# A change to a kernel

A Trainium2 kernel in raw Bass. Each change is traced through the code before it is run; then its result is given, and at the end why.

## The inputs

From the reference program:

~~~python
D_MODEL = 1024
BATCH = 1
SEQ = 1024
DEPTH = 2
DEC_BATCH = 8
DEC_SEQ = 16
PAST_LEN = 256
CHUNK = 64
N_EVEN = (DEPTH + 1) // 2
N_ODD = DEPTH // 2
EPS = 1e-6
F32 = jnp.float32
FOX_HEADS = 8
FOX_HEAD_DIM = 64
FOX_WIDTH = FOX_HEADS * FOX_HEAD_DIM
FOX_QBLOCK = 128
FOX_F_BIAS = 4.0
ML_HEADS = 4
ML_HEAD_DIM = 128
ML_WIDTH = ML_HEADS * ML_HEAD_DIM
ML_CONV = 4
ML_F_BIAS = 3.0
GLA_HEADS = 4
GLA_DK = 128
GLA_DV = 256
GLA_KW = GLA_HEADS * GLA_DK
GLA_VW = GLA_HEADS * GLA_DV
GLA_RANK = 16
GLA_TAU = 16.0
D_FF = 4 * D_MODEL
EVEN_SPLITS = (FOX_WIDTH, FOX_WIDTH, FOX_WIDTH, FOX_HEADS,
               2 * ML_WIDTH, ML_WIDTH, ML_WIDTH, ML_HEADS, ML_HEADS)
EVEN_IN = 3 * FOX_WIDTH + FOX_HEADS + 4 * ML_WIDTH + 2 * ML_HEADS
ODD_SPLITS = (GLA_KW, GLA_KW, GLA_VW, GLA_VW, GLA_RANK)
ODD_IN = 2 * GLA_KW + 2 * GLA_VW + GLA_RANK
kernel_name = "fox_mlstm_gla_streaming_step"
_drawn_inputs = setup_inputs
def setup_inputs(seed: int = 0) -> dict:
    key = jax.random.key(seed)
    ks = iter(jax.random.split(key, 32))
    def nrm(shape, scale=1.0):
        return jax.random.normal(next(ks), shape, F32) * scale
    D = D_MODEL
    return {
        "x_prompt": nrm((BATCH, SEQ, D)),
        "x_sample": nrm((DEC_BATCH, DEC_SEQ, D)),
        "cache_fox_k": nrm((N_EVEN, DEC_BATCH, PAST_LEN, FOX_HEADS, FOX_HEAD_DIM)),
        "cache_fox_v": nrm((N_EVEN, DEC_BATCH, PAST_LEN, FOX_HEADS, FOX_HEAD_DIM)),
        "cache_fox_logf": jax.nn.log_sigmoid(FOX_F_BIAS + nrm((N_EVEN, DEC_BATCH, PAST_LEN, FOX_HEADS))),
        "state_mlstm_c": nrm((N_EVEN, DEC_BATCH, ML_HEADS, ML_HEAD_DIM, ML_HEAD_DIM), 0.5),
        "state_mlstm_n": nrm((N_EVEN, DEC_BATCH, ML_HEADS, ML_HEAD_DIM), 0.5),
        "state_mlstm_m": nrm((N_EVEN, DEC_BATCH, ML_HEADS)),
        "state_mlstm_conv": nrm((N_EVEN, DEC_BATCH, ML_CONV - 1, 2 * ML_WIDTH)),
        "state_gla_s": nrm((N_ODD, DEC_BATCH, GLA_HEADS, GLA_DK, GLA_DV)),
        "norm_mix": 1.0 + nrm((DEPTH, D), 0.05),
        "norm_ffn": 1.0 + nrm((DEPTH, D), 0.05),
        "norm_final": 1.0 + nrm((D,), 0.05),
        "w_in_even": nrm((N_EVEN, D, EVEN_IN), D ** -0.5),
        "b_fox_f": FOX_F_BIAS + nrm((N_EVEN, FOX_HEADS), 0.5),
        "conv_w_ml": nrm((N_EVEN, ML_CONV, 2 * ML_WIDTH), ML_CONV ** -0.5),
        "conv_b_ml": nrm((N_EVEN, 2 * ML_WIDTH), 0.02),
        "b_ml_i": nrm((N_EVEN, ML_HEADS), 0.1),
        "b_ml_f": ML_F_BIAS + nrm((N_EVEN, ML_HEADS), 0.5),
        "g_ml": 1.0 + nrm((N_EVEN, ML_WIDTH), 0.05),
        "w_in_odd": nrm((N_ODD, D, ODD_IN), D ** -0.5),
        "w_gla_a2": nrm((N_ODD, GLA_RANK, GLA_KW), GLA_RANK ** -0.5),
        "b_gla_a": nrm((N_ODD, GLA_KW), 0.02),
        "g_gla": 1.0 + nrm((N_ODD, GLA_VW), 0.05),
        "w_out": nrm((DEPTH, D, D), D ** -0.5),
        "w_ff1": nrm((DEPTH, D, D_FF), D ** -0.5),
        "w_ff2": nrm((DEPTH, D_FF, D), D_FF ** -0.5),
    }
def setup_inputs(seed=0):
    import zlib
    import numpy as np
    out = dict(_drawn_inputs(seed))
    spreads = {}
    factors = {'cache_fox_logf': 2.783, 'b_gla_a': 5.824, 'g_gla': 3.23}
    for name, (base, spread) in spreads.items():
        noise = np.random.default_rng([zlib.crc32(name.encode()), seed]).standard_normal(out[name].shape)
        drawn = base * np.exp(spread * noise) if base else spread * noise
        out[name] = __import__('jax').numpy.asarray(drawn.astype(out[name].dtype))
    for name, factor in factors.items():
        out[name] = (out[name] * factor).astype(out[name].dtype)
    return out
~~~

## The kernel

This version passes the check below. Parts that the changes do not touch are left out, as marked.

~~~python
from contextlib import ExitStack
import numpy as np
import concourse.bass as bass
from concourse import mybir
F32 = mybir.dt.float32
F32R = mybir.dt.float32r
ALU = mybir.AluOpType
ACT = mybir.ActivationFunctionType
AX = mybir.AxisListType
P = 128
D = 1024
KC = D // P
SEQ, NSEQ, STEP, PAST = 1024, 8, 16, 256
T = SEQ + NSEQ * STEP
NT = T // P
PT = SEQ // P
GN = T // 3
FH, FD = 8, 64
MH, MD = 4, 128
# ... lines 20 to 22 left out
SLAB = 2048
# ... lines 24 to 36 left out
    same = (a // STEP) == (b // STEP)
# ... lines 38 to 48 left out
    sel = np.zeros((P, 8, P), np.float32)
# ... lines 50 to 68 left out
def streaming_step(nc, i, o, scratch, park_mo, park_mv, park_gv, park_cb):
    ctx = ExitStack()
    with ctx:
        def sb(name, shape):
            return ctx.enter_context(nc.sbuf_tensor(name, shape, F32))
        def sem(name):
            return ctx.enter_context(nc.semaphore(name))
# ... lines 76 to 85 left out
        lend = sb("lend", [P, 4 * SLAB])
        split = nc.alloc_sbuf_tensor_at("split", [P, 2, 2, SLAB], F32R, offset=at_split)
        masks = sb("masks", [P, C_N])
        sel = sb("sel", [P, 8, P])
        spare = sb("spare", [P, 2048])
        glrow = sb("glrow", [P, T])
# ... lines 92 to 96 left out
        ps = ctx.enter_context(nc.psum_tensor("ps", [P, 8, 512], F32))
# ... lines 98 to 102 left out
        def unit(k, n=4608, at=0):
            return span(k * UNIT + at, k * UNIT + at + n)
# ... lines 105 to 110 left out
        ident = mask(C_ID)
        convstate = few(KC * 27).rearrange("p (c n) -> p c n", c=KC)
# ... lines 113 to 121 left out
        pe_stage, act_stage, dve_stage, pool_stage = (sem(n) for n in ("pe_stage", "act_stage", "dve_stage", "pool_stage"))
# ... lines 123 to 127 left out
        gain_in = sem("gain_in")
        out_done = sem("out_done")
# ... lines 130 to 144 left out
            sem("s_" + n) for n in ("kt", "kts", "q", "s", "mx", "p", "pn", "pt", "pts", "o", "oev"))
        rows_in = [sem("rows_in0"), sem("rows_in1")]
# ... lines 147 to 154 stand in the diff
        norm_hi, mix_hi, mix_lo = sem("norm_hi"), sem("mix_hi"), sem("mix_lo")
        piece_out = [sem(f"piece_out{r}") for r in range(3)]
# ... lines 157 to 205 left out
        def enter(eng, stage):
            for s in (pe_stage, act_stage, dve_stage, pool_stage):
                eng.wait_ge(s, stage)
# ... lines 209 to 215 left out
        def tokens(k):
            return wide(k).rearrange("p (n d) -> p n d", n=NT)
# ... lines 218 to 224 left out
        MQ, MK, FK, FQ = fm(4), fm(5), fm(6), fm(7)
        FV, MO = tm(0, 512), fm(6)
        MV = unit(1, NT * MH * 129).rearrange("p (n h d) -> p n h d", n=NT, h=MH)
# ... lines 228 to 234 left out
        GQ, GKT, GG, GVT, CB = fm(6), fm(7), features(2), tokens(0), fm(4)
# ... lines 236 to 268 left out
        def scaled(dve, k, n):
# ... lines 270 to 274 left out
            dve.scalar_tensor_tensor(out=xs[:, n % 2], in0=x[:, n], scalar=rstd[:, n:n + 1], in1=gain_,
                                     op0=ALU.mult, op1=ALU.mult).then_inc(xs_ready, 1)
# ... lines 277 to 365 left out
        def as_groups(row):
            return row.rearrange("p (g t) -> p g t", g=3)
        def out_act(act, layer, sources, own):
            base = (OUT0, OUT1)[layer]
            if layer:
# ... lines 371 to 376 stand in the diff
                if n == 0:
                    hi_of(act, base + 1, free=True)
            for m in range(2, 5):
                hi_of(act, base + m)
            norm_tiles_act(act, 2 * layer + 1, own, w_add, 4 * NT * layer + 3 * NT)
# ... lines 382 to 388 stand in the diff
                pe.wait_ge(lo_ready, s + 1)
                for n in range(NT):
                    j = c * NT + n
                    if c == 0:
                        pe.wait_ge(mix_lo, NT * layer + n + 1)
# ... lines 394 to 404 stand in the diff
                    dve.wait_ge(x_in[j // 3], x_count(j // 3, 2, layer))
                xx = x[:, j % NT, (j // NT) * COLS:(j // NT + 1) * COLS]
                dve.tensor_tensor(xx, xx, ps[:, j % 4, 0:COLS], ALU.add).then_inc(w_add, 1)
            for n in range(NT):
                t = slice(n * P, (n + 1) * P)
                dve.wait_ge(mix_hi, NT * layer + n + 1)
                for c, src in enumerate(sources):
                    last = dve.tensor_tensor(part(4)[:, 4 * c:4 * c + 4, t], src[:, :, t],
                                             part(0)[:, 4 * c:4 * c + 4, t], ALU.subtract)
# ... lines 414 to 421 stand in the diff
        YBANK = (6, 7, 3, 4, 5, 0, 1, 2)
        YLAG = 4
        HTMP_ = (spare[:, 0:T], glrow[:, :])
# ... lines 425 to 506 left out
        def mlp_dve(dve, layer, x, hid):
            def body(blk, last):
                for j in range(HC):
                    tmp = HTMP_[j % 2]
                    dve.wait_ge(ff_relu, blk * HC + (layer * FF // P + j + 1))
                    dve.tensor_tensor(tmp, tmp, tmp, ALU.mult).then_inc(ff_sq, 1)
                    dve.wait_ge(ff_hi, blk * HC + (layer * FF // P + j + 1))
                    dve.tensor_tensor(hid[1][:, j], tmp, hid[0][:, j], ALU.subtract).then_inc(ff_lo, 1)
                def add(j, bank):
# ... lines 516 to 518 left out
                    dve.tensor_tensor(xx, xx, ps[:, bank, :], ALU.add).then_inc(ff_add, 1)
# ... lines 520 to 527 left out
            def final_tiles(add):
                for n in range(NT + 1):
# ... lines 530 to 539 left out
                    dve.scalar_tensor_tensor(out=unit(0, D, (m % 4) * D), in0=x[:, m], scalar=rstd[:, m:m + 1],
                                             in1=norm_parts(4)[2], op0=ALU.mult, op1=ALU.mult).then_inc(y_ready, 1)
# ... lines 542 to 554 left out
        SSQ, DEN, HSC = (few(NT * MH).rearrange("p (n h) -> p n h", n=NT) for _ in range(3))
# ... lines 556 to 569 left out
        def take(n):
            place[0] += n
            return span(place[0] - n, place[0])
# ... lines 573 to 576 left out
        QB = [take(640) for _ in range(2)]
        LOG_F = [take(384).rearrange("p (j r) -> p j r", j=3) for _ in range(2)]
        LNEW, SP, SPT_, PLF = take(128), take(384), take(384), take(128)
        SPT = SPT_.rearrange("p (j r) -> p j r", j=3)
        assert place[0] <= base2 + 2 * UNIT
        LATER = spare[:, 0:1152].rearrange("p (j k) -> p j k", j=3)
        place[0] = base2
        def take_heads(n):
            return [take(512).rearrange("p (h t) -> p h t", h=MH) for _ in range(n)]
        (WT,), GB, AT, QG, KW = (take_heads(n) for n in (1, 2, 2, 2, 2))
# ... lines 587 to 600 stand in the diff
        place[0] = 5 * UNIT
        LA = take(512).rearrange("p (h t) -> p h t", h=GH)
        QE = take(512).rearrange("p (h t) -> p h t", h=GH)
        KS2 = [take(512).rearrange("p (h t) -> p h t", h=GH) for _ in range(2)]
        DIFF = [take(512).rearrange("p (h t) -> p h t", h=GH) for _ in range(4)]
        assert place[0] <= 6 * UNIT
        KST = glrow[:, 512:1024].rearrange("p (h t) -> p h t", h=GH)
        SS = spare[:, 0:1024].rearrange("p (h v) -> p h v", h=GH)
        OO = spare[:, 1024:2048].rearrange("p (h v) -> p h v", h=GH)
# ... lines 610 to 651 left out
        def _(sp):
            def place_of(n, chunk):
                return raw[:, n % 2, :].rearrange("p (k n) -> p k n", n=chunk)
            def load(n, src):
                if n >= 2:
                    sp.wait_ge(lo_ready, n - 1)
# ... lines 658 to 662 left out
                else:
                    sp.dma_start(place_of(n, COLS), src).then_inc(raw_in[n % 2], 16)
            def tokens_in(x):
                for g in range(3):
# ... lines 667 to 669 left out
                    if g == 0:
                        sp.wait_ge(param_in, 16 * 6)
                sp.dma_start(x[:, PT], i["x_sample"].rearrange("b t d -> (b t) d")).then_inc(x_in[2], 16)
            sp.dma_start(masks[:, :], i["c_masks"]).then_inc(const_in, 16)
            tokens_in(tokens(4))
            for n, src in enumerate(first_slabs):
                load(n, src)
                if n == GATES0 + 4:
                    for t in range(NT):
                        sp.wait_ge(fkT_taken, t + 1)
                        dst = o["p_fox_k"][0, 0, t * P:(t + 1) * P].rearrange("t h d -> t (h d)") if t < PT \
                            else o["s_fox_k"][0].rearrange("b t h d -> (b t) (h d)")
                        sp.dma_start(dst, FKST).then_inc(fk_out, 16)
                if n == OUT0 + 1:
                    for stage in (pe_stage, act_stage, dve_stage, pool_stage):
                        sp.wait_ge(stage, S_FOX)
                    for r in range(3):
                        sp.wait_ge(piece_out[r], 16 * 2 * NT // 3)
                    rows = o["p_fox_v"][0, 0].rearrange("(n p) h d -> p n (h d)", p=P)
# ... lines 689 to 694 stand in the diff
                    tokens_in(tokens(2))
            def mlp(layer, base):
                w1 = i["w_ff1"][layer].rearrange("(k p) (b n) -> b p k n", p=P, n=COLS)
                w2 = i["w_ff2"][layer].rearrange("(b k p) n -> b p k n", p=P, k=HC)
                with sp.Fori(0, BLOCKS) as blk:
                    for j, w in ((0, w1), (1, w1), (2, w2), (3, w2)):
                        n = base + j
                        sp.wait_ge(lo_ready, blk * 4 + (n - 1))
                        src = w[bass.ds(blk * 2 + j, 1)] if j < 2 else w[bass.ds(blk, 1), :, :, (j - 2) * 512:(j - 1) * 512]
                        src = src.rearrange("o p k n -> (o p) k n")
                        sp.dma_start(place_of(n, COLS if j < 2 else 512), src).then_inc(raw_in[n % 2], 16)
            mlp(0, MLP0)
            for n, src in enumerate(odd_slabs):
                load(ODD + n, src)
                if ODD + n == OUT1 + 1:
                    for stage in (pe_stage, act_stage, dve_stage, pool_stage):
                        sp.wait_ge(stage, S_GLA)
                    for g, (c0, c1) in enumerate(((0, P), (P, 3 * P), (3 * P, T))):
                        sp.dma_start(CB[:, :, c0:c1], park_cb[:, :, c0:c1]).then_inc(cb_back[g], 16)
                        sp.dma_start(GVT[:, 3 * g:3 * g + 3], park_gv[3 * g * P:(3 * g + 3) * P].rearrange("(n p) d -> p n d", p=P)
                                     ).then_inc(gv_back[g], 16)
                    for stage in (pe_stage, act_stage, dve_stage, pool_stage):
                        sp.wait_ge(stage, S_OUT1)
                    for g in range(3):
                        at = slice(3 * g * D, (3 * g + 3) * D)
                        sp.dma_start(wide(6)[:, at], scratch[:, at]).then_inc(x_in[g], 16)
            mlp(1, MLP1)
        @block.gpsimd
        def _(pool):
            outs, pown = [0], [0]
            def put(dst, src):
                outs[0] += 16
                pool.dma_start(dst, src).then_inc(out_done, 16)
            def gain(k):
                pool.dma_start(norm_parts(k)[2], norms[k][3].partition_broadcast(P)).then_inc(gain_in, 16)
# ... lines 730 to 780 left out
            def low_sums(h):
                row = head_rows(h)[1]
# ... lines 783 to 785 left out
                pool.tensor_tensor(k[1][row], FNROW[row], k[0][row], ALU.subtract).then_inc(f_qz, 1)
# ... lines 787 to 794 left out
            low_part(QP[0], FQ, 0).then_inc(f_qz, 1)
# ... lines 796 to 825 left out
            pool.memset(MV[:, :, :, 128:129], 1.0)
            for n in range(NT):
                pool.dma_start(MV[:, n, :, 0:128],
                               park_mv[n * P:(n + 1) * P].rearrange("p (h d) -> p h d", h=MH)).then_inc(back_in, 16)
            leave(pool, pool_stage)
# ... lines 831 to 840 stand in the diff
                    pool.wait_ge(m_o, n - 1)
                pool.tensor_tensor(QG[n % 2], MQ[:, :, n * P:(n + 1) * P], GB[n % 2], ALU.mult).then_inc(m_q, 1)
            def heads_scaled(n):
                pool.wait_ge(h_root, n + 1)
                if n >= 2:
                    pool.wait_ge(h_tr, n - 1)
                pool.tensor_tensor(HST[n % 2], NUM[n % 2][:, :, 0:128], HSC[:, n].unsqueeze(2).broadcast_to([P, MH, MD]),
                                   ALU.mult).then_inc(h_hs, 1)
# ... lines 849 to 874 stand in the diff
            leave(pool, pool_stage)
            enter(pool, S_FF0)
            gain(2)
            mlp_pool(pool, 0, MLP0)
            leave(pool, pool_stage)
# ... lines 880 to 920 left out
            def state_factors(n):
                t = slice(n * P, (n + 1) * P)
                pool.wait_ge(l_eb, 2 * n + 1)
                pool.tensor_tensor(KS2[n % 2], KS2[n % 2], GKT[:, :, t], ALU.mult).then_inc(l_ks, 1)
                pool.wait_ge(l_eb, 2 * n + 2)
                pool.tensor_tensor(QE, QE, GQ[:, :, t], ALU.mult).then_inc(l_qe, 1)
# ... lines 927 to 953 left out
            pool.wait_ge(out_done, outs[0])
# ... lines 955 to 962 left out
            for n in range(NT):
                pool.wait_ge(y_ready, n + 1)
                dst = o["y_prompt"][0, n * P:(n + 1) * P] if n < PT else o["y_sample"].rearrange("b t d -> (b t) d")
                pool.dma_start(dst, unit(0, D, (n % 4) * D)).then_inc(slot_moved[n % 4], 16)
# ... lines 967 to 969 left out
        def _(pe):
            pe.wait_ge(const_in, 16)
            pe.wait_ge(param_in, 16 * 6)
            pe.transpose(ps[:, 0, 0:56], unit(0, P)[0:56, :], ident[0:56, 0:56]).then_inc(par_tr, 1)
# ... lines 974 to 1101 left out
            def seq_scores(b):
# ... lines 1103 to 1111 left out
                pe.matmul(out[:, 256:384], ident, mask(C_MW + 112 - STEP * b), start=False, stop=True).then_inc(s_s, 1)
# ... lines 1113 to 1125 left out
            def ml_inputs(n):
# ... lines 1127 to 1129 left out
                if n >= 4:
                    pe.wait_ge(h_mix, n - 3)
# ... lines 1132 to 1146 left out
                for h in range(MH):
                    last = pe.transpose(ps[:, 3, h * P:(h + 1) * P], MK[:, h, t], ident)
                last.then_inc(m_kt, 1)
            def heads_turn(n, bank):
                pe.wait_ge(h_hs, n + 1)
                for h in range(MH):
                    last = pe.transpose(ps[:, bank, h * P:(h + 1) * P], HST[n % 2][:, h], ident)
                last.then_inc(h_tr, 1)
            ml_inputs(0)
            for n in range(PT):
                ml_inputs(n + 1)
                if n >= 2:
                    pe.wait_ge(m_dm, n + 2)
                    heads_turn(n - 2, 0)
                pe.wait_ge(m_a, n + 1)
                pe.wait_ge(m_q, n + 1)
                pe.wait_ge(m_cn, n + 1)
                if n >= 1:
                    pe.wait_ge(m_num, n)
# ... lines 1166 to 1169 left out
                last.then_inc(m_o, 1)
                pe.wait_ge(m_kw, n + 1)
                for h in range(MH):
                    last = pe.matmul(ps[:, 6 + h // 2, (h % 2) * 129:(h % 2 + 1) * 129], KW[n % 2][:, h], MV[:, n, h],
                                     start=True, stop=True)
                last.then_inc(m_u, 1)
            pe.wait_ge(h_mix, PT - 2)
            heads_turn(PT - 2, 0)
            pe.wait_ge(m_cn, PT + 1)
            pe.wait_ge(m_a, PT + 1)
# ... lines 1180 to 1222 stand in the diff
            leave(pe, pe_stage)
            enter(pe, S_PROJ1)
# ... lines 1225 to 1335 left out
                    pe.matmul(state_bank(g), KEB[:, b], GVT[:, PT, h * GV:(h + 1) * GV],
                              start=True, stop=True).then_inc(l_u, 1)
# ... lines 1338 to 1344 stand in the diff
        @block.scalar
        def _(act):
            own = [0]
            rows = unit(0, P)
# ... lines 1349 to 1354 left out
            act.dma_start(unit(0, D, P)[0:24, :], i["state_mlstm_conv"][0].rearrange("b j f -> (b j) f")).then_inc(param_in, 16)
# ... lines 1356 to 1360 left out
            act.wait_ge(dve_stage, 1)
# ... lines 1362 to 1371 left out
            for j in range(20):
# ... lines 1373 to 1389 left out
                elif j < 12:
                    act.activation(as_groups(FQ[:, j - 8]), group(j), ACT.Copy, scale=FD ** -0.5).then_inc(fm_taken, 1)
# ... lines 1392 to 1442 left out
            def high_parts(h):
                r, row = head_rows(h)
# ... lines 1445 to 1447 left out
                act.activation(QP[h % 2][0][r], FQ[r, h // 2, 0:SEQ], ACT.Copy).then_inc(f_kh, 1)
            def high_sums(h):
                row = head_rows(h)[1]
                act.wait_ge(rows_in[h % 2], 16 * (h // 2 + 1))
                act.activation(KP[h % 2][0][row], FNROW[row], ACT.Copy).then_inc(f_nh, 1)
# ... lines 1453 to 1494 left out
            def ml_weights(n):
                act.wait_ge(m_gl, n + 1)
                if n >= 2:
                    act.wait_ge(m_cn, n)
                act.activation(GB[n % 2].rearrange("p h t -> p (h t)"), ps[:, 1, :], ACT.Exp).then_inc(m_g, 1)
# ... lines 1500 to 1503 left out
            def square(n, h):
                return act.activation(HJUNK[:, h], NUM[n % 2][:, h, 0:128], ACT.Square, accum_out=SSQ[:, n, h:h + 1])
            def ml_num(n):
                act.wait_ge(m_o, n + 1)
                if n >= 2:
                    act.wait_ge(h_hs, n - 1)
                act.activation(NUM[n % 2].rearrange("p (b h) d -> p b (h d)", b=2), ps[:, 4:6, 0:258], ACT.Copy).then_inc(m_num, 1)
                act.wait_ge(m_num, n + 1)
                for h in range(MH):
                    last = square(n, h)
                last.then_inc(m_sq, 1)
            def ml_root(n):
                act.wait_ge(h_mean, n + 1)
                link(act, act_own, own, act.activation(HSC[:, n], SSQ[:, n], ACT.Ln))
                act.activation(HSC[:, n], HSC[:, n], ACT.Exp, scale=-0.5).then_inc(h_root, 1)
# ... lines 1519 to 1527 left out
            act.wait_ge(c_ct, 1)
            act.activation(CN_OUT.rearrange("p h t -> p (h t)"), ps[:, 2, :], ACT.Copy)
            act.activation(NOUT[0:4, :], ps[0:4, 3, 0:P], ACT.Copy)
            act.activation(NCOL, ps[:, 3, P:P + 32], ACT.Copy)
# ... lines 1532 to 1555 stand in the diff
            enter(act, S_FF0)
            mlp_act(act, 0, MLP0, HID0, own)
            leave(act, act_stage)
# ... lines 1559 to 1584 left out
            for c in range(8):
# ... lines 1586 to 1590 left out
                act.activation(GG[:, c], GG[:, c], ACT.Copy, scale=g_gla[:, c:c + 1]).then_inc(fm_taken, 1)
# ... lines 1592 to 1602 left out
            def gla_exp_state(n):
# ... lines 1604 to 1611 left out
                else:
                    act.activation(ecl[:, n % 2], cb[:, :, STEP - 1:P:STEP], ACT.Exp).then_inc(l_eb, 1)
# ... lines 1614 to 1651 left out
        def _(dve):
            own = [0]
            def after(ins):
                link(dve, dve_own, own, ins)
# ... lines 1656 to 1772 left out
            def seq_queries(b):
# ... lines 1774 to 1783 left out
                dve.tensor_scalar(LP[:, 2], LNEW, mask(C_IND + b, 1), None, ALU.mult).then_inc(s_q, 1)
            def seq_max(b):
                dve.wait_ge(s_s, b + 1)
                after(dve.tensor_reduce(stat[:, 0:1], ps[:, 2 + b % 2, 0:384], AX.X, ALU.max))
                dve.tensor_scalar(stat[:, 1:2], stat[:, 0:1], -1.0, None, ALU.mult).then_inc(s_mx, 1)
# ... lines 1789 to 1791 left out
            for b in range(NSEQ):
                dve.wait_ge(s_p, b + 1)
                after(dve.reciprocal(stat[:, 3:4], stat[:, 2:3]))
                dve.tensor_scalar(SP, SP, stat[:, 3:4], None, ALU.mult).then_inc(s_pn, 1)
# ... lines 1796 to 1807 left out
            def ml_mask(n):
# ... lines 1809 to 1812 left out
                dve.tensor_tensor(WT, ps[:, 0, :].rearrange("p (h t) -> p h t", h=MH),
                                  mask(m).unsqueeze(1).broadcast_to([P, MH, P]), ALU.add).then_inc(m_dm, 1)
            def ml_products(n):
# ... lines 1816 to 1819 left out
                dve.tensor_tensor(AT[n % 2], WT, ps[:, 2, :].rearrange("p (h t) -> p h t", h=MH), ALU.mult).then_inc(m_a, 1)
                dve.wait_ge(m_kt, n + 1)
                if n == PT:
                    dve.tensor_copy(KW[n % 2].rearrange("p h t -> p (h t)"), ps[:, 3, :]).then_inc(m_kw, 1)
# ... lines 1824 to 1834 left out
            def ml_mean(n):
                dve.wait_ge(m_num, n + 1 if n < PT else PT + MH)
                den, d = NUM[n % 2][:, :, 128:129], DEN[:, n].unsqueeze(2)
                after(dve.scalar_tensor_tensor(out=d, in0=den, scalar=-1.0, in1=den, op0=ALU.mult, op1=ALU.max))
                after(dve.scalar_tensor_tensor(out=DEN[:, n], in0=enmT[:, n], scalar=1e18, in1=DEN[:, n], op0=ALU.min, op1=ALU.max))
                after(dve.scalar_tensor_tensor(out=DEN[:, n], in0=DEN[:, n], scalar=EPS, in1=DEN[:, n], op0=ALU.mult, op1=ALU.mult))
                dve.wait_ge(m_sq, n + 1)
                dve.scalar_tensor_tensor(out=SSQ[:, n], in0=SSQ[:, n], scalar=1.0 / MD, in1=DEN[:, n], op0=ALU.mult,
                                         op1=ALU.add).then_inc(h_mean, 1)
            def ml_mix(n, bank):
                dve.wait_ge(back_in, 16 * NT + 16)
                dve.wait_ge(h_tr, n + 1)
                for h in range(MH):
                    v = MO[:, h, n * P:(n + 1) * P]
                    last = dve.scalar_tensor_tensor(out=v, in0=ps[:, bank, h * P:(h + 1) * P], scalar=g_ml[:, h:h + 1], in1=v,
                                                    op0=ALU.mult, op1=ALU.mult)
                last.then_inc(h_mix, 1)
            ml_mask(0)
            ml_products(0)
            for n in range(PT):
                if n >= 1:
                    ml_state(n - 1).then_inc(m_cn, 1)
                ml_mask(n + 1)
                if n >= 1:
                    ml_mean(n - 1)
                ml_products(n + 1)
# ... lines 1861 to 1867 stand in the diff
            leave(dve, dve_stage)
# ... lines 1869 to 1897 stand in the diff
            leave(dve, dve_stage)
            enter(dve, S_PROJ1)
            dve.wait_ge(a_pre, 1)
            for m in range(4):
                dve.wait_ge(fm_taken, 20 + 5 + 2 * m + 1)
                dve.scalar_tensor_tensor(out=CTMP[:, m], in0=CB_[:, m], scalar=-1.0, in1=CB_[:, m], op0=ALU.mult,
                                         op1=ALU.min).then_inc(a_cb, 1)
                dve.wait_ge(a_e, m + 1)
                after(dve.scalar_tensor_tensor(out=CTMP[:, m], in0=CB_[:, m], scalar=0.0, in1=CTMP[:, m], op0=ALU.min,
                                               op1=ALU.subtract))
                after(dve.tensor_scalar(CTMP[:, m], CTMP[:, m], 1.0 / TAU, None, ALU.mult))
                dve.tensor_tensor_scan(CB_[:, m], RESET, CTMP[:, m], 0.0, ALU.mult, ALU.add).then_inc(a_scan, 1)
# ... lines 1910 to 1912 left out
            def gla_factors(n):
                t = slice(n * P, (n + 1) * P)
                for l in levels_of(n):
# ... lines 1916 to 1921 left out
                    dve.tensor_tensor(second, e_second, halves(GQ[:, :, t], w)[1], ALU.mult).then_inc(l_m, 1)
            def gla_choose(n, l):
# ... lines 1924 to 1926 left out
                dve.copy_predicated(LA, LEVEL_MASK[:, l].unsqueeze(1).broadcast_to([P, GH, P]), ring_bank(e)).then_inc(l_free, 1)
            def gla_state(n):
                dve.wait_ge(l_u, n + 1)
                for h in range(GH):
                    dve.scalar_tensor_tensor(out=SS[:, h], in0=SS[:, h], scalar=ecl[:, n % 2, h, 0:1], in1=half_banks(h),
                                             op0=ALU.mult, op1=ALU.add).then_inc(l_sn, 1)
            def gla_mix(n):
                for r in range(2):
# ... lines 1935 to 1937 left out
                    dve.tensor_tensor(v, v, ring_bank(e), ALU.mult).then_inc(l_free, 1)
# ... lines 1939 to 1960 left out
            for h in range(GH):
# ... lines 1962 to 1971 left out
                for b in range(NSEQ):
                    g = NSEQ * h + b
                    dve.wait_ge(l_u, PT + g + 1)
                    dve.scalar_tensor_tensor(out=SNEW[h % 2][:, b // 4, b % 4], in0=SIN[h % 2][:, b // 4, b % 4],
                                             scalar=ecl[:, PT % 2, h, b:b + 1], in1=state_bank(g),
                                             op0=ALU.mult, op1=ALU.add).then_inc(l_sn, 1)
# ... lines 1978 to 1984 stand in the diff
INPUTS = ["x_prompt", "x_sample", "cache_fox_k", "cache_fox_v", "cache_fox_logf", "state_mlstm_c", "state_mlstm_n",
# ... lines 1986 to 1988 left out
OUTPUTS = {
    "y_prompt": (1, SEQ, D), "y_sample": (NSEQ, STEP, D),
    "p_fox_k": (1, 1, SEQ, FH, FD), "p_fox_v": (1, 1, SEQ, FH, FD), "p_fox_logf": (1, 1, SEQ, FH),
    "p_mlstm_c": (1, 1, MH, MD, MD), "p_mlstm_n": (1, 1, MH, MD), "p_mlstm_m": (1, 1, MH),
    "p_mlstm_conv": (1, 1, 3, D), "p_gla_s": (1, 1, GH, GK, GV),
# ... lines 1994 to 2017 left out
~~~

## The check

Each version is built for the chip and then run in the instruction-level simulator with its race detector on. The run must end, and the outputs must be finite and agree with the reference within bounds. A version can fail by a data race, a semaphore race, a deadlock, NaN or inf, wrong values, a read of memory that it has not written, or a refusal by the build. The simulator fills memory that was never written with NaN and refuses most reads of bytes that still belong to an earlier tile. The race detector takes semaphore waits and drains, with what follows from them, as order. Queue order serves between TensorE's matmuls and transposes, except in the row-tile case below; on another engine it does not order a compute instruction's write after an earlier compute instruction's read, whatever the distance. It also counts as data races, when nothing orders them, two engines on one PSUM bank and 32-partition quadrant, reads included; two matmuls from different row tiles of one tiling mode into one bank and quadrant; and two Pool instructions in which different Q7 cores both read or both write the same 16 partitions, the cores being counted from each operand's start partition. A wait on an engine's compute instruction covers its earlier compute instructions. Most reads of SBUF or PSUM bytes last written under another tensor's name are refused, padding included.

## Change 1, to the kernel above

~~~diff
--- before.py
+++ after.py
@@ -147,8 +147,8 @@
         slot_moved = [sem(f"slot_moved{r}") for r in range(4)]
         m_b, m_gl, m_s, m_kt, m_dm, m_w, m_g, m_q, m_a, m_kw, m_o, m_num, m_sq, m_u, m_cn = (
             sem("m_" + n) for n in ("b", "gl", "s", "kt", "dm", "w", "g", "q", "a", "kw", "o", "num", "sq", "u", "cn"))
-        c_in, c_tr, c_ev, c_qg, c_kw, c_u, c_cn, c_ct, c_ctev, c_o, c_out = (
-            sem("c_" + n) for n in ("in", "tr", "ev", "qg", "kw", "u", "cn", "ct", "ctev", "o", "out"))
+        c_in, c_tr, c_ev, c_qg, c_kw, c_u, c_cn, c_ct, c_zero, c_o, c_out = (
+            sem("c_" + n) for n in ("in", "tr", "ev", "qg", "kw", "u", "cn", "ct", "zero", "o", "out"))
         h_mean, h_root, h_hs, h_tr, h_mix = (sem("h_" + n) for n in ("mean", "root", "hs", "tr", "mix"))
         w_y, w_add = sem("w_y"), sem("w_add")
         ff_h, ff_relu, ff_sq, ff_hi, ff_lo, ff_y, ff_add = (sem("ff_" + n) for n in ("h", "relu", "sq", "hi", "lo", "y", "add"))
@@ -371,6 +371,8 @@
                 hi_of(act, base, free=True)
             for n in range(NT):
                 t = slice(n * P, (n + 1) * P)
+                if n == PT and not layer:
+                    act.wait_ge(h_mix, NT)
                 for c, src in enumerate(sources):
                     last = act.activation(part(0)[:, 4 * c:4 * c + 4, t], src[:, :, t], ACT.Copy)
                 last.then_inc(mix_hi, 1)
@@ -382,7 +384,7 @@
         def out_pool(pool, layer):
             for m in range(0 if layer else 1, 5):
                 lo_of(pool, (OUT0, OUT1)[layer] + m)
-        def out_pe(pe, layer):
+        def out_pe(pe, layer, between):
             h = part(0), part(4)
             for c in range(4):
                 s = (OUT0, OUT1)[layer] + c
@@ -394,11 +396,13 @@
                     if j >= 4:
                         pe.wait_ge(w_add, 4 * NT * layer + j - 3)
                     proj_tm(pe, ps[:, j % 4, 0:COLS], s, h, n, n == 0).then_inc(w_y, 1)
+                    if j == 0:
+                        between()
                     if c == 3 and n >= 2:
                         tile_turn(pe, 2 * layer + 1, n - 2)
             tile_turn(pe, 2 * layer + 1, NT - 2)
             tile_turn(pe, 2 * layer + 1, NT - 1)
-        def out_dve(dve, layer, x, sources):
+        def out_dve(dve, layer, x, sources, between):
             def add(j):
                 dve.wait_ge(w_y, 4 * NT * layer + j + 1)
                 if j < NT and j % 3 == 0:
@@ -414,8 +418,12 @@
                 last.then_inc(mix_lo, 1)
                 if n >= 1:
                     add(n - 1)
+                if n == 2:
+                    between()
             for j in range(NT - 1, 3 * NT):
                 add(j)
+            if not layer:
+                dve.wait_ge(out_done, STATES_OUT)
             norm_tiles_dve(dve, 2 * layer + 1, lambda n: add(3 * NT + n))
         HC = HB // P
         YJ = 2 * NT
@@ -587,14 +595,18 @@
         CN = take(MH * 129).rearrange("p (h d) -> p h d", h=MH)
         NUM = [take(MH * 129).rearrange("p (h d) -> p h d", h=MH) for _ in range(2)]
         HST = take_heads(2)
-        CNS = take(NSEQ * 129).rearrange("p (b d) -> p b d", b=NSEQ)
-        NROW, NOUT = take(128), take(128)
-        NCOL, NNEW = take(32), take(36)
+        CNS = [take(NSEQ * 129), unit(5, NSEQ * 129, 2048)]
+        CNS = [row.rearrange("p (b d) -> p b d", b=NSEQ) for row in CNS]
+        NROW, NOUT, NB = take(128), take(128), take(512)
+        NCOL, NNEW, NGATE = take(32), take(4), take(40)
         assert place[0] <= base2 + 2 * UNIT
-        CRAW = [unit(0, 1024, 1024 * h).rearrange("p (b d) -> p b d", b=NSEQ) for h in range(MH)]
-        QGB = lend[:, T:T + NSEQ * 144]
-        KWB = lend[:, 2 * T:2 * T + 1024].rearrange("p (b d) -> p b d", b=NSEQ)
+        CRAW = [unit(0, 1024, 1024 * h) for h in range(2)] + [spare[:, 1024 * h:1024 * (h + 1)] for h in range(2)]
+        CRAW = [row.rearrange("p (b d) -> p b d", b=NSEQ) for row in CRAW]
+        QGB = [lend[:, T:T + NSEQ * 144], unit(4, NSEQ * 144, 1024)]
+        KWB = [unit(5, 1024, 1024 * r).rearrange("p (b d) -> p b d", b=NSEQ) for r in range(2)]
+        CONV_ROWS = unit(4, 1024)
         CN_OUT = AT[1 - PT % 2]
+        STATES_OUT = 16 * 11
         HJUNK = lend[:, 3328:3840].rearrange("p (h d) -> p h d", h=MH)
         EL = [lend[:, 3584 * r:3584 * (r + 1)].rearrange("p (l h t) -> p l h t", l=7, h=GH)
               for r in range(2)]
@@ -689,6 +701,12 @@
                     sp.dma_start(FV[:, 0:2], rows[:, 0:2]).then_inc(fv_in[0], 16)
                     sp.dma_start(FV[:, 2:PT], rows[:, 2:PT]).then_inc(fv_in[1], 16)
                     sp.dma_start(FV[:, PT], o["s_fox_v"][0].rearrange("b t h d -> (b t) (h d)")).then_inc(fv_in[1], 16)
+                    for stage in (pe_stage, act_stage, dve_stage, pool_stage):
+                        sp.wait_ge(stage, S_ML)
+                    sp.dma_start(NROW[0:32, :], i["state_mlstm_n"][0].rearrange("b h d -> (b h) d")).then_inc(c_in, 16)
+                    sp.dma_start(NB[0:NSEQ, :], i["state_mlstm_n"][0].rearrange("b h d -> b (h d)")).then_inc(c_in, 16)
+                    for h in range(MH):
+                        sp.dma_start(CRAW[h], i["state_mlstm_c"][0, :, h].rearrange("b e d -> e b d")).then_inc(c_in, 16)
                 if n == OUT0 + 2:
                     for stage in (pe_stage, act_stage, dve_stage, pool_stage):
                         sp.wait_ge(stage, S_OUT0)
@@ -831,10 +849,6 @@
             enter(pool, S_ML)
             pool.dma_start(fm(6), park_mo).then_inc(back_in, 16)
             pool.memset(CN.rearrange("p h d -> p (h d)"), 0.0).then_inc(m_cn, 1)
-            pool.memset(QGB, 0.0)
-            pool.dma_start(NROW[0:32, :], i["state_mlstm_n"][0].rearrange("b h d -> (b h) d")).then_inc(c_in, 16)
-            for h in range(MH):
-                pool.dma_start(CRAW[h], i["state_mlstm_c"][0, :, h].rearrange("b e d -> e b d")).then_inc(c_in, 16)
             def gated_queries(n):
                 pool.wait_ge(m_g, n + 1)
                 if n >= 2:
@@ -849,26 +863,35 @@
             gated_queries(0)
             for n in range(PT):
                 gated_queries(n + 1)
+                if n == 0:
+                    pool.memset(QGB[0], 0.0).then_inc(c_zero, 1)
                 if n >= 1:
                     heads_scaled(n - 1)
             heads_scaled(PT - 1)
             leave(pool, pool_stage)
             enter(pool, S_MLS)
+            pool.memset(QGB[1], 0.0).then_inc(c_zero, 1)
             put(o["p_mlstm_c"][0, 0].rearrange("h e d -> e h d"), CN_OUT)
             put(o["p_mlstm_n"][0, 0], NOUT[0:4, :])
+            pool.wait_ge(c_o, 1)
+            put(o["p_mlstm_conv"][0, 0], CONV_ROWS[0:3, :])
+            put(o["s_mlstm_conv"][0].rearrange("b j f -> (b j) f"), CONV_ROWS[3:27, :])
             lo_of(pool, OUT0)
-            for h in range(MH):
-                pool.wait_ge(c_ctev, h + 1)
-                pool.dma_start(o["s_mlstm_c"][0, :, h].rearrange("b e d -> e b d"), CRAW[h]).then_inc(c_out, 16)
+            def state_to(h):
+                pool.wait_ge(c_cn, h + 1)
+                return o["s_mlstm_c"][0, :, h].rearrange("b e d -> e b d")
+            for h in range(2):
+                pool.dma_start(state_to(h), CRAW[h]).then_inc(c_out, 16)
+                if h == 0:
+                    put(o["s_mlstm_n"][0].rearrange("b h d -> b (h d)"), NB[0:NSEQ, :])
+            pool.wait_ge(c_out, 16 * 2)
+            pool.wait_ge(out_done, outs[0])
+            put(state_to(2), CRAW[2])
             heads_scaled(PT)
-            pool.wait_ge(c_o, 1)
-            put(o["s_mlstm_n"][0].rearrange("b h d -> (b h) d"), NROW[0:32, :])
-            cs = KWB.rearrange("p b d -> p (b d)")
-            put(o["p_mlstm_conv"][0, 0], cs[0:3, :])
-            put(o["s_mlstm_conv"][0].rearrange("b j f -> (b j) f"), cs[3:27, :])
-            pool.wait_ge(c_out, 16 * MH)
-            pool.wait_ge(out_done, outs[0])
             leave(pool, pool_stage)
+            enter(pool, S_OUT0)
+            put(state_to(3), CRAW[3])
+            gain(1)
             enter(pool, S_OUT0)
             gain(1)
             out_pool(pool, 0)
@@ -1180,43 +1203,53 @@
             for h in range(MH):
                 last = pe.transpose(ps[:, 2, h * P:(h + 1) * P], CN[:, h, 0:128], ident)
             pe.wait_ge(m_kw, PT + 1)
-            pe.wait_ge(c_in, 16 * MH + 16)
-            pe.transpose(ps[0:4, 3, 0:P], NNEW[:, 32:36], ident)
+            pe.wait_ge(c_in, 16 * MH + 32)
+            pe.transpose(ps[0:4, 3, 0:P], NNEW, ident)
             pe.transpose(ps[:, 3, P:P + 32], NROW[0:32, :], ident[0:32, 0:32]).then_inc(c_ct, 1)
             pe.wait_ge(m_g, PT + 1)
             heads_turn(PT - 1, 1)
             leave(pe, pe_stage)
             enter(pe, S_MLS)
-            pe.wait_ge(c_in, 16 * MH + 16)
-            for h in range(MH):
+            def states_turn(h):
                 for b in range(NSEQ):
                     last = pe.transpose(ps[:, b // 4, (b % 4) * P:(b % 4 + 1) * P], CRAW[h][:, b], ident)
                 last.then_inc(c_tr, 1)
+            pe.wait_ge(c_in, 16 * MH + 32)
+            states_turn(0)
+            for c in range(KC):
+                last = pe.transpose(ps[0:27, 6 + c // 4, (c % 4) * P:(c % 4 + 1) * P], convstate[:, c], ident)
+            last.then_inc(c_ct, 1)
+            for h in range(MH):
+                last = pe.matmul(ps[0:NSEQ, 3, h * P:(h + 1) * P], WT[:, h, STEP - 1:P:STEP], KW[PT % 2][:, h],
+                                 start=True, stop=True)
+            last.then_inc(c_ct, 1)
+            for h in range(MH):
                 pe.wait_ge(c_ev, h + 1)
+                if h + 1 < MH:
+                    states_turn(h + 1)
                 pe.wait_ge(c_qg, h + 1)
-                out = ps[:, 4, 0:129]
+                if h == 1:
+                    pe.wait_ge(c_cn, 1)
+                if h >= 2:
+                    pe.wait_ge(m_num, PT + h - 1)
+                out = ps[:, 2 + h % 2, 0:129]
                 pe.matmul(out, AT[PT % 2][:, h], MV[:, PT, h], start=True, stop=False)
                 for b in range(NSEQ):
-                    last = pe.matmul(out, QGB[:, b * P:(b + 1) * P], CNS[:, b], start=False, stop=(b == NSEQ - 1))
+                    last = pe.matmul(out, QGB[h % 2][:, b * P:(b + 1) * P], CNS[h % 2][:, b], start=False, stop=(b == NSEQ - 1))
                 last.then_inc(m_o, 1)
                 pe.wait_ge(c_kw, h + 1)
-                for b in range(NSEQ):
-                    last = pe.matmul(ps[:, 5 + b // 3, (b % 3) * 129:(b % 3 + 1) * 129], KWB[:, b], MV[:, PT, h],
-                                     start=True, stop=True)
+                if h == 1:
+                    pe.wait_ge(c_o, 1)
+                if h >= 2:
+                    pe.wait_ge(c_cn, h)
+                for c in range(2):
+                    last = pe.matmul(ps[:, 4 + 2 * (h % 2) + c, :], MV[:, PT, h, 0:128],
+                                     KWB[h % 2][:, 4 * c:4 * c + 4].rearrange("p b d -> p (b d)"), start=True, stop=True)
                 last.then_inc(c_u, 1)
-                pe.wait_ge(c_cn, h + 1)
-                for b in range(NSEQ):
-                    last = pe.transpose(ps[:, b // 4, (b % 4) * P:(b % 4 + 1) * P], CNS[:, b, 0:128], ident)
-                last.then_inc(c_ct, 1)
-                pe.wait_ge(c_ctev, h + 1)
-            pe.transpose(ps[0:32, 2, 0:P], NNEW[:, 0:32], ident)
-            for c in range(KC):
-                last = pe.transpose(ps[0:27, 5 + c // 4, (c % 4) * P:(c % 4 + 1) * P], convstate[:, c], ident)
-            last.then_inc(c_ct, 1)
-            heads_turn(PT, 3)
             leave(pe, pe_stage)
             enter(pe, S_OUT0)
-            out_pe(pe, 0)
+            enter(pe, S_OUT0)
+            out_pe(pe, 0, lambda: heads_turn(PT, 4))
             leave(pe, pe_stage)
             enter(pe, S_FF0)
             mlp_pe(pe, 0, MLP0, (part(0), part(4)), HID0)
@@ -1338,7 +1371,7 @@
             gla_turn(PT)
             leave(pe, pe_stage)
             enter(pe, S_OUT1)
-            out_pe(pe, 1)
+            out_pe(pe, 1, lambda: None)
             leave(pe, pe_stage)
             enter(pe, S_FF1)
             mlp_pe(pe, 1, MLP1, (part(0), part(4)), HID1)
@@ -1532,24 +1565,31 @@
             ml_root(PT - 1)
             leave(act, act_stage)
             enter(act, S_MLS)
+            def states_in(h):
+                act.wait_ge(c_tr, h + 1)
+                if h >= 2:
+                    act.wait_ge(m_o, PT + h - 1)
+                act.activation(CNS[h % 2][:, :, 0:128], ps[:, 0:2, :].rearrange("p b (s d) -> p (b s) d", s=4), ACT.Copy)
+                act.activation(CNS[h % 2][:, :, 128:129], NCOL.rearrange("p (b h) -> p b h", h=MH)[:, :, h:h + 1],
+                               ACT.Copy).then_inc(c_ev, 1)
+            def sample_num(h):
+                act.wait_ge(m_o, PT + h + 1)
+                act.activation(NUM[PT % 2][:, h], ps[:, 2 + h % 2, 0:129], ACT.Copy).then_inc(m_num, 1)
+                act.wait_ge(m_num, PT + h + 1)
+                return square(PT, h)
+            states_in(0)
+            states_in(1)
+            act.wait_ge(c_ct, 2)
+            act.activation(CONV_ROWS[0:27, :].rearrange("p (a f) -> p a f", a=2), ps[0:27, 6:8, :], ACT.Copy).then_inc(c_o, 1)
             hi_of(act, OUT0, free=True)
             for h in range(MH):
-                act.wait_ge(c_tr, h + 1)
-                act.activation(CNS[:, :, 0:128], ps[:, 0:2, :].rearrange("p b (s d) -> p (b s) d", s=4), ACT.Copy)
-                act.activation(CNS[:, :, 128:129], NCOL.rearrange("p (b h) -> p b h", h=MH)[:, :, h:h + 1], ACT.Copy).then_inc(c_ev, 1)
-                act.wait_ge(m_o, PT + h + 1)
-                act.activation(NUM[PT % 2][:, h], ps[:, 4, 0:129], ACT.Copy).then_inc(m_num, 1)
-                act.wait_ge(m_num, PT + h + 1)
-                last = square(PT, h)
-                if h == MH - 1:
-                    last.then_inc(m_sq, 1)
-                act.wait_ge(c_ct, h + 2)
-                act.activation(CRAW[h].rearrange("p (a b) d -> p a (b d)", a=2), ps[:, 0:2, :], ACT.Copy).then_inc(c_ctev, 1)
-            act.wait_ge(c_ct, MH + 2)
-            act.activation(NROW[0:32, :], ps[0:32, 2, 0:P], ACT.Copy)
-            act.activation(KWB.rearrange("p (a b) d -> p a (b d)", a=2)[0:27], ps[0:27, 5:7, :], ACT.Copy).then_inc(c_o, 1)
+                last = sample_num(h)
+                if h + 2 < MH:
+                    states_in(h + 2)
+            last.then_inc(m_sq, 1)
             ml_root(PT)
             leave(act, act_stage)
+            enter(act, S_OUT0)
             enter(act, S_OUT0)
             out_act(act, 0, (FQ, MO), own)
             leave(act, act_stage)
@@ -1861,7 +1901,7 @@
                 if n >= 2:
                     ml_mix(n - 2, 0)
             after(ml_state(PT - 1))
-            dve.tensor_copy(NNEW[:, 32:36].unsqueeze(2), CN[:, :, 128:129]).then_inc(m_cn, 1)
+            dve.tensor_copy(NNEW.unsqueeze(2), CN[:, :, 128:129]).then_inc(m_cn, 1)
             ml_mix(PT - 2, 0)
             ml_mean(PT - 1)
             ml_mix(PT - 1, 1)
@@ -1869,29 +1909,48 @@
             enter(dve, S_MLS)
             dve.wait_ge(m_kw, PT + 1)
             dve.wait_ge(m_q, PT + 1)
-            for h in range(MH):
-                if h >= 1:
-                    dve.wait_ge(m_o, PT + h)
-                    dve.wait_ge(c_u, h)
-                dve.tensor_copy(QGB.rearrange("p (b x) -> p b x", x=144)[:, :, 0:STEP],
+            def sample_inputs(h):
+                dve.wait_ge(c_zero, min(h + 1, 2))
+                if h >= 2:
+                    dve.wait_ge(m_o, PT + h - 1)
+                dve.tensor_copy(QGB[h % 2].rearrange("p (b x) -> p b x", x=144)[:, :, 0:STEP],
                                 QG[PT % 2][:, h].rearrange("p (b t) -> p b t", b=NSEQ)).then_inc(c_qg, 1)
+                if h >= 2:
+                    dve.wait_ge(c_u, h - 1)
                 for b in range(NSEQ):
                     e = b * STEP + STEP - 1
-                    last = dve.tensor_scalar(KWB[:, b], KW[PT % 2][:, h], WT[:, h, e:e + 1], None, ALU.mult)
+                    last = dve.tensor_scalar(KWB[h % 2][:, b], KW[PT % 2][:, h], WT[:, h, e:e + 1], None, ALU.mult)
                 last.then_inc(c_kw, 1)
+            def sample_state(h):
                 dve.wait_ge(c_u, h + 1)
                 for b in range(NSEQ):
                     e = b * STEP + STEP - 1
-                    last = dve.scalar_tensor_tensor(out=CNS[:, b], in0=CNS[:, b], scalar=GB[PT % 2][:, h, e:e + 1],
-                                                    in1=ps[:, 5 + b // 3, (b % 3) * 129:(b % 3 + 1) * 129],
+                    last = dve.scalar_tensor_tensor(out=CRAW[h][:, b], in0=CRAW[h][:, b], scalar=GB[PT % 2][:, h, e:e + 1],
+                                                    in1=ps[:, 4 + 2 * (h % 2) + b // 4, (b % 4) * P:(b % 4 + 1) * P],
                                                     op0=ALU.mult, op1=ALU.add)
-                after(last)
-                dve.tensor_copy(NNEW[:, 0:32].rearrange("p (b h) -> p b h", h=MH)[:, :, h:h + 1], CNS[:, :, 128:129]).then_inc(c_cn, 1)
-            ml_mean(PT)
-            ml_mix(PT, 3)
+                last.then_inc(c_cn, 1)
+            sample_inputs(0)
+            gates = NGATE[0:NSEQ, 0:32].rearrange("p (h b) -> p h b", h=MH)
+            after(dve.tensor_tensor(gates, GB[PT % 2][0:NSEQ, :, STEP - 1:P:STEP],
+                                    ident[0:NSEQ, 0:NSEQ].unsqueeze(1).broadcast_to([NSEQ, MH, NSEQ]), ALU.mult))
+            after(dve.tensor_reduce(NGATE[0:NSEQ, 32:36], gates, AX.X, ALU.add))
+            dve.wait_ge(c_ct, 3)
+            dve.wait_ge(c_in, 16 * MH + 32)
+            for h in range(MH):
+                d = slice(h * P, (h + 1) * P)
+                dve.scalar_tensor_tensor(out=NB[0:NSEQ, d], in0=NB[0:NSEQ, d], scalar=NGATE[0:NSEQ, 32 + h:33 + h],
+                                         in1=ps[0:NSEQ, 3, d], op0=ALU.mult, op1=ALU.add)
+            sample_inputs(1)
+            for h in range(MH):
+                if h == MH - 1:
+                    ml_mean(PT)
+                sample_state(h)
+                if h + 2 < MH:
+                    sample_inputs(h + 2)
             leave(dve, dve_stage)
             enter(dve, S_OUT0)
-            out_dve(dve, 0, tokens(2), (FQ, MO))
+            enter(dve, S_OUT0)
+            out_dve(dve, 0, tokens(2), (FQ, MO), lambda: ml_mix(PT, 4))
             leave(dve, dve_stage)
             enter(dve, S_FF0)
             mlp_dve(dve, 0, tokens(2), HID0)
@@ -1978,7 +2037,7 @@
             gla_mix(PT)
             leave(dve, dve_stage)
             enter(dve, S_OUT1)
-            out_dve(dve, 1, tokens(6), (GG[:, 0:4], GG[:, 4:8]))
+            out_dve(dve, 1, tokens(6), (GG[:, 0:4], GG[:, 4:8]), lambda: None)
             leave(dve, dve_stage)
             enter(dve, S_FF1)
             mlp_dve(dve, 1, tokens(6), HID1)
~~~

### Trace

1. Hunks in order.
 - Semaphores: `c_ctev` goes, `c_zero` comes.
 - `out_act`: the last tile of layer 0 waits `h_mix >= NT`.
 - `out_pe`: takes `between`, called after j = 0.
 - `out_dve`: takes `between`, called at n = 2, and waits `out_done >= STATES_OUT` in layer 0.
 - Buffers: `CNS`, `QGB`, `KWB` doubled (units 4, 5, lend); `CRAW[2:4]` in `spare`; new `NB`, `NGATE`, `CONV_ROWS`; `STATES_OUT = 176`.
 - SP: the state loads move here, behind `S_ML`, onto `c_in`.
 - Pool: the loads go; new memsets, a new order of stores, and a second `enter`/`gain(1)` pair.
 - PE, Act, DVE: the sample states become a two-slot pipeline on banks 0-1, 2-3, 4-5, 6-7; `heads_turn(PT, 4)` and `ml_mix(PT, 4)` move into the output stage; `enter(.., S_OUT0)` appears twice.
 - Layer 1: passes empty lambdas.

2. State loads. SP issues six DMAs on `c_in` (`NROW`, `NB`, four `CRAW`), 96 in all. PE waits `16 * MH + 32 = 96`, and so does DVE before it touches `NB`. Only totals are waited for. SP waits for all four stages to reach `S_ML` first. `load(OUT0 + 1)` stands before that block, and slab `OUT0 + 2` needs `lo_ready` from `lo_of(pool, OUT0)`, which runs in the MLS stage without needing a further slab. No cycle shows.

3. PSUM in the sample loop.
 - `states_turn(h + 1)` overwrites banks 0-1 after `c_ev >= h + 1`, Act's second copy of head h, which covers the first.
 - Head 0 output is in bank 2. Head 1 uses bank 3, where the `NB` product sits; DVE read it before `sample_state(0)`, and PE waits `c_cn >= 1`. Head 2 waits `m_num >= PT + 1`, head 3 `PT + 2`, so banks 2 and 3 have been evacuated.
 - Updates: head 0 in banks 4-5, head 1 in 6-7. The convolution rows in 6-7 are protected by `c_o >= 1`; heads 2 and 3 wait `c_cn >= 2` and `>= 3`.
 Each output is at most one bank wide (512 fp32), so the banks close.

4. Slots in the sample loop. `QGB[h % 2]` is rewritten at h = 2 after `m_o >= PT + 1`, head 0's last matmul; `KWB` after `c_u >= 1`. `CNS[0]` is rewritten by Act after the same `m_o`. `QGB[0]` has `c_zero >= 1`, `QGB[1]` `c_zero >= 2`. Units 4 and 5 carried `MQ` and `MK`, whose printed readers are in the ML stage, before `enter(.., S_MLS)`. These close.

5. Stores. `CRAW[0:2]` leave with `c_out`, waited to 32 before Pool leaves MLS; `CONV_ROWS`, `NB` and `CN_OUT` are covered by `out_done, outs[0]`. Heads 2 and 3 lie in `spare` and may still be stored in the output stage; DVE's `out_done >= 176` stands before the norm. The MLS and OUT0 puts are seven, so 176 requires four earlier puts, whose lines are left out. Nothing printed contradicts that.

6. The delayed transpose. Where does its source live?
 `HST = take_heads(2)` comes after `place[0] = base2`. Offsets from `base2`: `WT` 512, and `GB`, `AT`, `QG`, `KW` 1024 each, giving 4608; `CN` 516, `NUM` 1032, giving 6156. So `HST[0]`, the slot of n = PT = 8, takes 6156 to 6668.
 `base2` itself is left out. The carve-up is bounded by `base2 + 2 * UNIT`, and the live neighbours are `MV` in unit 1, `MQ` and `MK` in 4 and 5, `MO` and `FQ` in 6 and 7, and `CRAW` in 0. Two adjacent free units leave only 2 and 3. `tokens(2)` is `wide(2)`, and its 9216 columns lie in those two units.

7. Who writes there in the output stage? SP has
 `if n == OUT0 + 2:` then `sp.wait_ge(stage, S_OUT0)` for the four stages, then `tokens_in(tokens(2))`.
 In tokens of 1024 columns, 6156 falls at tile 6, column 12; `HST[0]` is columns 12 to 523 of tile 6, which a prompt load writes.
 The new reader is `out_pe(pe, 0, lambda: heads_turn(PT, 4))`, invoked after `if j == 0:`. PE reaches it after `enter(pe, S_OUT0)` (both copies wait the same value), after `lo_ready`, `mix_lo >= 1` and one projection.
 SP's DMA and PE's transposes are therefore both released by the same stage values. Is there any edge from PE's read to SP's write? `load(OUT0 + 2)` waits only on `lo_ready` of slab `OUT0`, produced in MLS. Nothing PE signals after j = 0 is awaited by SP before `tokens_in`.
 Nor do PE's waits help: `h_hs >= PT + 1` only proves that Pool wrote `HST[0]`. Before the change `heads_turn(PT, 3)` ran before `leave(pe, pe_stage)`, so the stage wait ordered it. That edge is gone. The write can land during or before the read: a data race, and if lost, wrong head values for the sample rows.

8. The moved mix. `ml_mix(PT, 4)` reads bank 4, `MO` and `g_ml`; Act holds back tile 8 with `h_mix >= NT`. PE's transpose comes after projection 0, which needs only `mix_lo >= 1`. DVE gives `mix_lo` 1 to 3 and adds 0 and 1 before `between()`; add(1) needs projection 1, which follows the transpose on PE and needs only `mix_lo >= 2`. No cycle.

9. The doubled Pool block. After the change the order is
 `enter(pool, S_OUT0)`, `put(state_to(3), CRAW[3])`, `gain(1)`, `enter(pool, S_OUT0)`, `gain(1)`, `out_pool(pool, 0)`.
 `gain(1)` is `pool.dma_start(norm_parts(1)[2], ...).then_inc(gain_in, 16)`. The second `enter` waits stage values that the first already met, so nothing waits for the first DMA. Both write the same bytes of `norm_parts(1)[2]`. The Trainium skill's DMA page says that two DMAs, even through one engine's queue, are not ordered, and that the completion semaphore is the order available. This is an unordered write-after-write on every schedule.

10. A consequence of the same line: `gain_in` is now 16 higher than its consumers expect from here on, and two increments in flight can meet a wait for the first. The waits on `gain_in` are left out, so the exact count cannot be shown. Such a wait would come at the norm, after the second DMA has been issued.

11. Ranking. The doubled `gain(1)` is certain: it occurs early in the output stage, as soon as Pool enters. The `HST[0]` read against `tokens_in(tokens(2))` belongs to the same stage and is also unordered. Both are accesses to SBUF with no order. The semaphore miscount on `gain_in` is met later. No fault was found in the earlier MLS stage. The forecast is a data race at the start of the first output projection.

Verdict before the run: it fails with a data race (chance of passing: 3 in 100).

### Result

The version failed with a data race.

~~~text
RaceCondition: Single-core race (core 0)
WRITE(sel) without proper synchronization with prior op WRITE(sel) that updates gain_in to 32, but this WRITE only waited on gain_in >= 16. Both are SDMA packets (numbered per (queue, engine) ring, over the whole run, in the order their producers registered them): prior is packets on SWDGE queue 0 (qPoolDynamic) engines 0,1,2,3,4,5,6,7,8,9,10,11,12,13,14,15 (#96 on engine 0); current is packets on SWDGE queue 0 (qPoolDynamic) engines 0,1,2,3,4,5,6,7,8,9,10,11,12,13,14,15 (#97 on engine 0): same ring (engine 0), but no packet from #96 up to (not including) #97 carries DMB or WB, and a bit on th [cut]
Prior Instruction I-629 :  PL DMACopy out=[dt.float32@sel_set:[[1024, 128], [1, 1024]]] in=[dt.float32@norm_ffn_set:[[0, 128], [1, 1024]]] queue=qPoolDynamic mode=Copy oob_is_err=True cce_op=AluOpType.bypass single_packet=False ant_dge_precooked=False  update:S[gain_in]+=16
Current Instruction I-634 :  PL DMACopy wait:S[pool_stage]>=7 out=[dt.float32@sel_set:[[1024, 128], [1, 1024]]] in=[dt.float32@norm_ffn_set:[[0, 128], [1, 1024]]] queue=qPoolDynamic mode=Copy oob_is_err=True cce_op=AluOpType.bypass single_packet=False ant_dge_precooked=False  update:S[gain_in]+=16
~~~

## Trying a fix

Step 9 found this: I-629 and I-634 are the two `gain(1)` writes of `sel`, and the latter waits only for `pool_stage`. One must go, with its repeated `enter`. Step 7's `HST[0]` read needs an order too: SP can wait `h_tr >= NT` before `tokens_in(tokens(2))`.

~~~diff
--- before.py
+++ after.py
@@ -711,4 +711,5 @@
                     for stage in (pe_stage, act_stage, dve_stage, pool_stage):
                         sp.wait_ge(stage, S_OUT0)
+                    sp.wait_ge(h_tr, NT)
                     tokens_in(tokens(2))
             def mlp(layer, base):
@@ -892,6 +893,4 @@
             enter(pool, S_OUT0)
             put(state_to(3), CRAW[3])
-            gain(1)
-            enter(pool, S_OUT0)
             gain(1)
             out_pool(pool, 0)
~~~

One gain load remains, so `sel` is written once and `gain_in` regains its count. The ninth `h_tr` increment follows the last read of `HST[0]`. The new wait closes no cycle: the PE's transpose needs projection 0 and `mix_lo >= 1`, and `add(0)`, which waits for the token load, comes after that. The left-out norm lines and `STATES_OUT`, with four likely earlier puts, are the remaining risk. Chance of passing: 77 in 100.

The patched version passed the check.

The run confirms that with one `gain(1)` and the `h_tr` wait the check is met; the patched version was not run on a chip. The second hunk, which removes one `gain(1)`, cures the reported fault. PE, Act and DVE keep their repeated `enter`, so the repeated entry itself did no harm. The first hunk, the `h_tr` wait, was not tested alone, and the place of `HST[0]` rests on the left-out `base2`. That wait holds back all three groups, though by step 7 the bytes lie in tile 6, which group 2 loads.

## Why change 1 failed

The Trainium skill's DMA page gives the deciding rule: sharing a queue does not order a DMA's write after an earlier DMA's write; a wait on the earlier one's completion semaphore does. Before the change, Pool called `gain(1)` once at this place.

For the slot of step 7, the rule is that a stage wait orders only what ran before `leave`. A read moved past it needs another order before the bytes are reused, such as a wait on a count that follows the read.

On a chip the two gain writes carry the same bytes, so their overlap alone spoils no value. The harm would come through the count: `gain_in` stands 16 too high, and two in-flight DMAs on one semaphore can meet a wait early. The consumers' waits are left out, so chip damage is not settled; not run.

The trace in hindsight. Step 9 decided the case. Step 10, the count of `gain_in`, rests on left-out waits and stays open.

Steps 6 and 7 name a second fault. Their offsets recount to 6156 to 6668, but the place rests on the left-out `base2`, and no message reports it, so it is likely and not shown by a run. The patched version orders that read by `h_tr >= NT`: nine calls of `heads_turn` bring the count to nine. Step 5's four earlier puts also rest on left-out lines; 176/16 less seven is four.

To carry over. When two DMAs write the same bytes, as when a change repeats a DMA helper, check that the second is ordered after the first one's full completion count, directly or through other waits; a repeated wait on values that the first entry already met adds no order. When a read moves past a stage's end, check what still orders it before the next write of its bytes.
